# A change to a kernel

A Trainium2 kernel in Tile for eight cores. Each change is traced through the code before it is run; then its result is given, and at the end why.

## The inputs

From the reference program:

~~~python
D_MODEL = 2048
BATCH = 1
SEQ = 512
DEPTH = 1
SGU_WIDTH = D_MODEL // 2
SGU_CHUNK = 128
SGU_GROUPS = 8
SGU_GROUP_DIM = SGU_WIDTH // SGU_GROUPS
HY_WIDTH = D_MODEL // 2
HY_ORDER = 2
HY_SHORT = 3
HY_EMB = 33
HY_BANDS = (HY_EMB - 1) // 2
HY_FILTER_HIDDEN = 64
HY_DIRS = 2
HY_DECAY_TARGET = 1e-2
HY_FAST_DECAY = 0.3
HY_SLOW_DECAY = 1.5
HY_FILTER_INIT_SCALE = 0.05
N_BRANCHES = 2
D_FF = 4 * D_MODEL
IN_WIDTH = 2 * SGU_WIDTH + (HY_ORDER + 1) * HY_WIDTH + N_BRANCHES * D_MODEL
N_MOD = 6
DEEPNORM_ALPHA = (2.0 * DEPTH) ** 0.25
DEEPNORM_BETA = (8.0 * DEPTH) ** -0.25
LN_EPS = 1e-5
kernel_name = "hybrid_gmlp_hyena_deepnorm_adaln_block"
~~~

The reference program's inputs, by name, type and shape, before any split over the cores:

~~~text
x: bfloat16 [1, 512, 2048]
c: bfloat16 [1, 2048]
w_ada: bfloat16 [1, 2048, 12288]
b_ada: bfloat16 [1, 12288]
w_in: bfloat16 [1, 2048, 9216]
b_in: bfloat16 [1, 9216]
sgu_ln_g: bfloat16 [1, 1024]
sgu_ln_b: bfloat16 [1, 1024]
sgu_w: bfloat16 [1, 8, 128, 128]
sgu_b: bfloat16 [1, 8, 128]
hy_conv_w: bfloat16 [1, 3, 3072]
hy_conv_b: bfloat16 [1, 3072]
hy_w1: bfloat16 [1, 33, 64]
hy_b1: bfloat16 [1, 64]
hy_w2: bfloat16 [1, 64, 64]
hy_b2: bfloat16 [1, 64]
hy_freq: bfloat16 [1, 64]
hy_w3: bfloat16 [1, 64, 4096]
hy_skip: bfloat16 [1, 2, 1024]
w_branch_a: bfloat16 [1, 1024, 2048]
w_branch_b: bfloat16 [1, 1024, 2048]
w_o: bfloat16 [1, 2048, 2048]
b_o: bfloat16 [1, 2048]
ln1_g: bfloat16 [1, 2048]
ln1_b: bfloat16 [1, 2048]
w_m1: bfloat16 [1, 2048, 8192]
b_m1: bfloat16 [1, 8192]
w_m2: bfloat16 [1, 8192, 2048]
b_m2: bfloat16 [1, 2048]
ln2_g: bfloat16 [1, 2048]
ln2_b: bfloat16 [1, 2048]
~~~

## The kernel

This version passes the check below. Parts that the changes do not touch are left out, as marked.

~~~python
import math
from contextlib import contextmanager
import ml_dtypes
import numpy as np
import concourse.bass as bass
import concourse.tile as tile
from concourse import mybir
BF = mybir.dt.bfloat16
F32 = mybir.dt.float32
ACT = mybir.ActivationFunctionType
ALU = mybir.AluOpType
AX = mybir.AxisListType
GROUPS = [list(range(8))]
AXES = ("core_a", "core_b", "hbm")
L = 512
ALPHA = 2.0 ** 0.25
EPS = 1e-5
MAGIC = 1.5 * 2.0 ** 23
def input_shard_spec():
    return {
        "x": (None, None, AXES),
        "c": (None, AXES),
# ... lines 23 to 39 left out
def _split3(a):
    a = a.astype(np.float32)
    hi = a.astype(ml_dtypes.bfloat16)
    r = a - hi.astype(np.float32)
    mid = r.astype(ml_dtypes.bfloat16)
    lo = (r - mid.astype(np.float32)).astype(ml_dtypes.bfloat16)
    return hi, mid, lo
def _tiles(m):
    return np.ascontiguousarray(m.reshape(-1, 128, m.shape[1]).transpose(1, 0, 2))
def _constants():
    bf = ml_dtypes.bfloat16
    k = np.concatenate([np.arange(256), 511 - np.arange(256)]).astype(np.float64)
    t = np.arange(256, dtype=np.float64)
    lo = np.cos(np.pi / 512 * np.outer(t + 0.5, k + 0.5))
    hi = np.cos(np.pi / 512 * np.outer(511.5 - t, k + 0.5))
    fdft = np.stack([_tiles(lo + hi), _tiles(lo - hi)], 1).astype(bf)
    idft = np.stack([_tiles((lo + hi).T / 2), _tiles((lo - hi).T / 2)], 1).astype(bf)
    kdft = np.empty((128, 2, 2, 2, 256))
    sign = np.where(np.arange(256) % 2 == 0, 1.0, -1.0)
    for par in range(2):
        arg = np.pi / 512 * np.outer(2 * t + par, k[:256] + 0.5)
        kdft[:, 0, par] = _tiles(np.cos(arg))
        kdft[:, 1, par] = _tiles(-np.sin(arg) * sign)
    kdft = kdft.astype(bf)
    order = np.concatenate([np.arange(0, L, 2), np.arange(1, L, 2)])
    tl = np.linspace(0.0, 1.0, L, dtype=np.float32)[:, None]
    omega = (2.0 * math.pi * np.arange(L, dtype=np.float32)[:, None] / L).astype(np.float32)
    bands = np.linspace(1e-4, 15, 16, dtype=np.float32)[None, :]
    feats = np.concatenate([tl, np.cos(bands * omega), -np.sin(bands * omega)], -1).astype(np.float32)
    feats = np.stack([p.T for p in _split3(feats[order])], 1)
    lo, hi = math.log(1e-2) / 1.5, math.log(1e-2) / 0.3
    deltas = np.abs(np.linspace(lo, hi, 1024, dtype=np.float32))
    win = (np.exp(-tl * deltas) / 512.0).astype(bf)[order]
    eye = np.eye(128, dtype=np.float32)
    return dict(fdft=fdft, idft=idft, kdft=kdft, feats=np.ascontiguousarray(feats), win=win, eye=eye.astype(bf))
def kernel(tc, ins, outs):
    nc = tc.nc
    class Ordered:
        def __init__(self, eng, names):
            self.eng, self.names = eng, names
        def __getattr__(self, n):
            f = getattr(self.eng, n)
            if n not in self.names:
                return f
            return lambda *a, **k: tc.keep_in_program_order(f(*a, **k))
    v = Ordered(nc.vector, ("tensor_copy", "tensor_tensor", "tensor_scalar", "scalar_tensor_tensor", "tensor_reduce",
                            "reciprocal", "memset"))
    s = Ordered(nc.scalar, ("activation", "copy", "dma_start"))
    pe = Ordered(nc.tensor, ("matmul", "transpose"))
    K = {n: nc.inline_tensor(a, name="const_" + n) for n, a in _constants().items()}
    I = {n: a for n, a in ins.items()}
    out = outs[0]
    pid = nc.sync.partition_id()
    dma = Ordered(nc.sync, ("dma_start",)).dma_start
    with tc.sbuf_pool(name="sb", bufs=1) as sb, tc.psum_pool(name="ps", bufs=1) as pp:
        def T(shape, dt=F32, name=None, tag=None):
            return sb.tile(list(shape), dt, name=name, tag=tag or name)
        def acc(name):
            return pp.tile([128, 512], F32, name=name, tag="acc", bufs=3)
        def ch(name):
            return pp.tile([128, 512], F32, name=name, tag="ch", bufs=3)
        turn = [0]
        def any_acc(name):
            turn[0] += 1
            return (acc, ch)[turn[0] % 2](name)
        def sm(name, shape=(128, 512), dt=F32):
            return pp.tile(list(shape), dt, name=name, tag="sm", bufs=2)
        def pinned(ins):
            seen = nc.cur_bb.bb.instructions
            at = next(i for i in range(len(seen) - 1, -1, -1) if seen[i] is ins)
            prev = next((i for i in reversed(seen[:at]) if i.engine == ins.engine), None)
            if prev is not None:
                tc.add_manual_dep(ins, prev.name, mybir.DependencyInfo(mybir.DependencyClass.NoSync, mybir.DependencyReason.DATA),
                                  reason="program order")
        @contextmanager
        def block(outs_, n, name):
            with tc.collective(replica_groups=GROUPS, shared_outs=outs_, sems=n, stream=name) as cc:
                for sig in cc.barrier_signals:
                    pinned(sig)
                yield cc
        def send(cc, i, dst, src, sync, pat):
            inc = cc.remote_dma_broadcast_einops(dst, src, remote_sem=cc.sems[i], repeat=pat)
            pinned(cc.last_trigger.ins)
            cc.wait_inc(cc.sems[i], inc, acquire=[sync])
        def xchg(dst, src, pat, name):
            with block([dst], 1, name) as cc:
                send(cc, 0, dst, src, cc.shared_outs[0], pat)
        crow = T([2, 128], BF, "crow")
        s.dma_start(out=crow[:], in_=I["c"][0, :].rearrange("(a b) -> a b", b=128))
        eye = T([128, 128], BF, "eye")
        dma(out=eye[:], in_=K["eye"][:, :])
# ... lines 131 to 140 left out
        dma(out=w2r[:], in_=I["hy_w2"][0])
        badar = T([96, 128], BF, "badar")
        dma(out=badar[:], in_=I["b_ada"][0, :].rearrange("(a b) -> a b", b=128))
# ... lines 144 to 151 left out
        wina = T([128, 16 * 1152], BF, "wina", tag="RB")
        win = wina[:, 0:16 * 640].rearrange("p (k g c) -> p k g c", k=16, c=128)
        wgt = wina[:, 16 * 640:16 * 1152].rearrange("p (g k c) -> p g k c", g=2, c=256)
        wiv = I["w_in"][0]
        w5 = wiv[:, 0:5120].rearrange("d (g c) -> d g c", c=1024)
        w4 = wiv[:, 5120:9216].rearrange("(k p) (g c) -> p g k c", p=128, c=2048)
        KS = [2 * r + j for j in range(2) for r in range(8)]
        def load_win(k):
            dma(out=win[:, k], in_=w5[k * 128:(k + 1) * 128, :, bass.ds(pid * 128, 128)])
        w3 = T([64, 4, 128], BF, "w3", tag="a1")
        dma(out=w3[:], in_=I["hy_w3"][0].rearrange("h (g c) -> h g c", c=1024)[:, :, bass.ds(pid * 128, 128)])
        wind = T([128, 4, 128], BF, "wind", tag="a2")
        dma(out=wind[:], in_=K["win"][:, :].rearrange("(n p) c -> p n c", p=128)[:, :, bass.ds(pid * 128, 128)])
        skr = T([1, 2, 128], BF, "skr")
        dma(out=skr[:], in_=I["hy_skip"][:, :, :])
        load_win(KS[0])
        ct = T([128, 16384], BF, "ct")
        xall = ct[:, 0:8192].rearrange("p (r j f) -> p r j f", r=8, j=2)
        wo = ct[:, 8192:12288].rearrange("p (k c) -> p k c", c=256)
        gt = ct[:, 12288:14336].rearrange("p (n a c) -> p n a c", n=4, c=128)
        spec = ct[:, 14336:16384].rearrange("p (k i o c) -> p k i o c", k=4, i=2, o=2)
        et = T([128, 16384], BF, "et")
        kdft = et[:, 0:2048].rearrange("p (i a n f) -> p i a n f", i=2, a=2, n=2)
# ... lines 175 to 179 left out
        xto = T([128, 2, 512], BF, "xto")
        pxt = [sm(f"pxt{j}", (128, 512), BF) for j in range(2)]
        def transpose_x():
            for j in range(2):
                for n in range(4):
                    pe.transpose(pxt[j][:, n * 128:(n + 1) * 128], xt[:, n, j * 128:(j + 1) * 128], eye[:])
        ones = T([128, 128], BF, "ones")
# ... lines 187 to 189 left out
        pc = pp.tile([128, 2], BF, name="pc", tag="ch", bufs=3)
# ... lines 191 to 199 left out
        def sin_layer(p_in, b, nm):
            y = T([64, 512], F32, "sy" + nm, tag=f"q{b}")
            v.tensor_scalar(y[:], p_in, fb[:, 2:3], fb[:, b:b + 1], ALU.mult, ALU.add)
            n = T([64, 512], F32, "sn" + nm, tag="q2")
            v.tensor_scalar(n[:], y[:], MAGIC, MAGIC, ALU.add, ALU.subtract)
            v.tensor_tensor(y[:], y[:], n[:], ALU.subtract)
            return y
        def first_layer():
            pr0 = pp.tile([128, 4], BF, name="pr0", tag="ch", bufs=3)
# ... lines 209 to 221 left out
        def second_layer():
            s.activation(h1[:], y1s[0][:], ACT.Sin, scale=6.283185)
            pe.matmul(p2[0:64, :], w2[:], h1[:], start=True, stop=True)
        def modpart(lo, hi, wsl, nm, mid={}):
            n = hi - lo
            pm = any_acc("pm" + nm)
            for q in range(n):
                if q in mid:
                    mid[q]()
                for j in range(2):
                    pe.matmul(pm[:, q:q + 1], wsl(j, q), csil[:, j:j + 1], start=(j == 0), stop=(j == 1))
            part = T([128, n], F32, "mpart" + nm)
            s.copy(part[:], pm[:, 0:n])
            return part
        def modsum(al, lo, hi):
            v.tensor_reduce(mods[:, lo:hi], al.rearrange("p r f -> p f r"), AX.X, ALU.add)
            v.tensor_tensor(mods[:, lo:hi], mods[:, lo:hi], badc[:, lo:hi], ALU.add)
        pb = sm("pb", (128, 96), BF)
        badc = T([128, 96], F32, "badc")
        def bias():
            pe.transpose(pb[:], badar[:], eye[0:96, 0:96])
            v.tensor_copy(badc[:], pb[:])
        mpa = modpart(0, 32, lambda j, q: wada1[:, j, q * 128:(q + 1) * 128], "a", {16: first_layer})
        bias()
        second_layer()
        v.tensor_copy(win[0:1, 2:16:2, 0, 0:1], mpa[0:1, 0:7].unsqueeze(2))
        v.tensor_copy(win[0:1, 1:16:2, 0, 0:1], mpa[0:1, 0:8].unsqueeze(2))
        v.tensor_copy(kdft[0:1, 0, 0, 0, 0:1], mpa[0:1, 0:1])
        mala = T([128, 8, 32], F32, "mala", tag="mal")
        with block([mala[:], xall], 3, "in") as cc:
            send(cc, 0, mala[:], mpa[:], mala[:], "R p f -> S p R f")
            send(cc, 1, xall[:, :, 0, :], xto[:, 0, :], xall[:, :, 0, :], "R p f -> S p R f")
            modsum(mala[:], 0, 32)
            sc1p = T([128, 16], F32, "sc1p")
            v.tensor_scalar(sc1p[:], mods[:, 16:32], 1.0, None, ALU.add)
            y2 = sin_layer(p2[0:64, :], 1, "2")
            h2f = T([64, 512], BF, "h2f", tag="a4")
            s.activation(h2f[:], y2[:], ACT.Sin, scale=6.283185)
            v.tensor_copy(xto[:, 1, :], pxt[1][:])
            send(cc, 2, xall[:, :, 1, :], xto[:, 1, :], xall[:, :, 1, :], "R p f -> S p R f")
        small = []
        small.append(lambda: dma(out=rowsa[0:5, :], in_=bv[0:5120].rearrange("(g c) -> g c", c=1024)[:, bass.ds(pid * 128, 128)]))
        for t in range(3):
            small.append(lambda t=t: dma(out=rowsa[9 + 3 * t:12 + 3 * t, :],
                         in_=I["hy_conv_w"][0, t, :].rearrange("(g c) -> g c", c=1024)[:, bass.ds(pid * 128, 128)]))
        small.append(lambda: dma(out=rowsa[18:21, :], in_=I["hy_conv_b"][0, :].rearrange("(g c) -> g c", c=1024)[:, bass.ds(pid * 128, 128)]))
        vbr = T([1, 128], BF, "vbr")
        small.append(lambda: dma(out=vbr[:], in_=bv[1024:2048][bass.ds(pid * 128, 128)].unsqueeze(0)))
        for g in range(2):
            small.append(lambda g=g: dma(out=rowsa[5 + 2 * g:7 + 2 * g, :],
                         in_=bv[5120 + 2048 * g:7168 + 2048 * g][bass.ds(pid * 256, 256)].rearrange("(a b) -> a b", b=128)))
        small.append(lambda: dma(out=rowsb[0:1, :], in_=I["sgu_ln_g"][:, :]))
        small.append(lambda: dma(out=rowsb[1:3, :], in_=I["b_o"][0, :].rearrange("(a b) -> a b", b=128)))
        for j, n in ((24, "ln1_g"), (26, "ln1_b")):
            small.append(lambda j=j, n=n: dma(out=rowsb[j - 21:j - 19, :], in_=I[n][0, bass.ds(pid * 256, 256)].rearrange("(a b) -> a b", b=128)))
        small.append(lambda: dma(out=rowsb[7:15, :], in_=I["b_m1"][0, :].rearrange("(a b) -> a b", b=128)))
        sgw = T([128, 128], BF, "sgw")
        small.append(lambda: dma(out=sgw[:], in_=I["sgu_w"][0, 0]))
        lbrb = T([1, 128], BF, "lbrb")
        small.append(lambda: dma(out=lbrb[:], in_=I["sgu_ln_b"][:, :]))
        sbrb = T([1, 128], BF, "sbrb")
        small.append(lambda: dma(out=sbrb[:], in_=I["sgu_b"][0]))
        for k in KS[1:]:
            load_win(k)
            if k == KS[3]:
                dma(out=kdft, in_=K["kdft"][:, :, :, :, :])
            elif small:
                small.pop(0)()
        dma(out=fdft, in_=K["fdft"][:, :, :, :])
        dma(out=idft, in_=K["idft"][:, :, :, :])
        for g in range(2):
            for q in range(2):
                dma(out=wgt[:, g, 8 * q:8 * q + 8, :], in_=w4[:, g, 8 * q:8 * q + 8, bass.ds(pid * 256, 256)])
                if small:
                    small.pop(0)()
        while small:
            small.pop(0)()
        lrow = T([32, 128], BF, "lrow")
        dma(out=lrow[0:16, :], in_=I["ln1_g"][0, :].rearrange("(a b) -> a b", b=128))
        dma(out=lrow[16:32, :], in_=I["ln1_b"][0, :].rearrange("(a b) -> a b", b=128))
        dma(out=wba, in_=I["w_branch_a"][0].rearrange("(k p) c -> p k c", p=128))
        dma(out=wbb, in_=I["w_branch_b"][0].rearrange("(k p) c -> p k c", p=128))
        rt = T([128, 16384], BF, "rt")
        wada2 = rt[:].rearrange("p (b j c) -> p b j c", b=4, j=2)
        wm1 = rt[:].rearrange("p (b k c) -> p b k c", b=4, k=16)
        l2r = T([128, 3, 256], BF, "l2r")
        for i in range(4):
            dma(out=wada2[:, i], in_=wav[:, :, 4096 + i * 2048:6144 + i * 2048])
        def load_late():
            dma(out=wo, in_=I["w_o"][0].rearrange("(k p) c -> p k c", p=128))
            for j, n in enumerate(("ln2_g", "ln2_b", "b_m2")):
                dma(out=l2r[:, j, :], in_=I[n][:, :].to_broadcast([128, 256]))
        w3p = T([64, 2, 2, 128], BF, "w3p", tag="a3")
        v.tensor_tensor(w3p[:, 0], w3[:, 0:2], w3[:, 2:4], ALU.add)
        v.tensor_tensor(w3p[:, 1], w3[:, 0:2], w3[:, 2:4], ALU.subtract)
        def filt(n):
            p = (acc if n == 2 else sm)(f"pg{n}")
            pe.matmul(p[:], h2f[:, n * 128:(n + 1) * 128], w3p[:].rearrange("h a b c -> h (a b c)"), start=True, stop=True)
            v.tensor_tensor(gt[:, n], p[:].rearrange("p (a c) -> p a c", c=128),
                            wind[:, n, :].unsqueeze(1).to_broadcast([128, 4, 128]), ALU.mult)
            if n == 0:
                v.scalar_tensor_tensor(gt[0:1, 0, 0:2, :], skr[:], 1.0 / 512.0, gt[0:1, 0, 0:2, :], ALU.mult, ALU.add)
        xf = xall.rearrange("p r j f -> p (r j) f")
        def modulate(i):
            k = KS[i]
            v.tensor_scalar(xf[:, k, :], xf[:, k, :], sc1p[:, k:k + 1], mods[:, k:k + 1], ALU.mult, ALU.add)
        pacc = {g: (ch if g > 1 else acc)(f"pin{g}") for g in range(5)}
        def inproj(i):
            k = KS[i]
            for g in (2, 3, 4, 0):
                pe.matmul(pacc[g][:], win[:, k, g, :], xf[:, k, :], start=(i == 0), stop=(i == 15))
            for n in range(4):
                pe.matmul(pacc[1][:, n * 128:(n + 1) * 128], xf[:, k, n * 128:(n + 1) * 128], win[:, k, 1, :],
                          start=(i == 0 and n == 0), stop=False, skip_group_check=True)
        def spectrum(kt):
            ps = [sm(f"psp{kt}{a}") for a in range(2)]
            for a in range(2):
                for ri in range(2):
                    for n in range(2):
                        pe.matmul(ps[a][:, ri * 256:(ri + 1) * 256], kdft[:, ri, a, n, kt * 128:(kt + 1) * 128],
                                  gt[:, 2 * a + n, 2 * ri:2 * ri + 2, :].rearrange("p a c -> p (a c)"), start=(n == 0), stop=(n == 1))
            se = T([128, 512], F32, f"se{kt}", tag="q3")
            s.copy(se[:], ps[0][:])
            for a, op in ((0, ALU.add), (1, ALU.subtract)):
                v.tensor_tensor(spec[:, kt + 2 * a].rearrange("p a b c -> p (a b c)"), se[:], ps[1][:], op)
        for i in range(2):
            modulate(i)
        inproj(0)
        filt(0)
        filt(1)
        modulate(2)
        inproj(1)
        filt(2)
        modulate(3)
# ... lines 356 to 361 left out
        inproj(3)
        spectrum(1)
        for i in range(8, 16):
            modulate(i)
        for i in range(4, 16):
            inproj(i)
            if i == 13:
                cola = T([128, 21], F32, "cola")
                pra = sm("pra", (128, 21), BF)
                pe.transpose(pra[:], rowsa[:], eye[0:21, 0:21])
                v.tensor_copy(cola[:], pra[:])
        for n in range(4):
            pe.matmul(pacc[1][:, n * 128:(n + 1) * 128], ones[0:1, :], vbr[:], start=False, stop=(n == 3), skip_group_check=True)
        zc = T([128, 3, 512], BF, "zc", tag="SZ")
        zps = [T([128, 514], F32, f"zp{g}", tag=f"z{g}") for g in range(3)]
        c0s = [T([128, 512], F32, f"cv{g}", tag=("q0", "q1", "q4")[g]) for g in range(3)]
        for g in range(3):
            v.memset(zps[g][:, 0:1], 0.0)
            v.memset(zps[g][:, 513:514], 0.0)
        def conv_a(g):
            s.activation(zps[g][:, 1:513], pacc[2 + g][:], ACT.Identity, bias=cola[:, 2 + g:3 + g])
            s.activation(c0s[g][:], zps[g][:, 0:512], ACT.Identity, bias=cola[:, 18 + g:19 + g], scale=cola[:, 9 + g:10 + g])
        def conv_v(g):
            zp, c0 = zps[g], c0s[g]
            v.scalar_tensor_tensor(c0[:], zp[:, 1:513], cola[:, 12 + g:13 + g], c0[:], ALU.mult, ALU.add)
            v.scalar_tensor_tensor(zc[:, g, :], zp[:, 2:514], cola[:, 15 + g:16 + g], c0[:], ALU.mult, ALU.add)
        ut = T([128, 4, 128], BF, "ut0", tag="b0")
        x1t = T([128, 4, 128], BF, "x1t", tag="b1")
        def fold(src):
            eo = T([128, 2, 256], BF, f"eo{src}", tag=("b2", "b3")[src])
            v.tensor_tensor(eo[:, 0, :], zc[:, src, 0:256], zc[:, src, 511:255:-1], ALU.add)
            v.tensor_tensor(eo[:, 1, :], zc[:, src, 0:256], zc[:, src, 511:255:-1], ALU.subtract)
            return eo
        def tok_major(src, dst, eo):
            p = sm(f"pzt{src}", (128, 512), BF)
            for n in range(4):
                pe.transpose(p[:, n * 128:(n + 1) * 128], eo[:, n // 2, n % 2 * 128:n % 2 * 128 + 128], eye[:])
            v.tensor_copy(dst[:].rearrange("p n c -> p (n c)"), p[:])
# ... lines 400 to 411 left out
        def fill(n):
            for _ in range(n):
                next(steps, None)
# ... lines 415 to 425 left out
        vg = T([128, 4, 128], F32, "vg", tag="q5")
        vst = T([128, 8], F32, "vst")
        vsq = T([128, 128], F32, "vsq")
# ... lines 429 to 436 left out
        with block([vsa[:], yall[0], yall[1]], 3, "y") as cc:
            send(cc, 0, vsa[:], vst[:], vsa[:], "R p f -> S p R f")
            yfs = [T([128, 4, 128], BF, f"yf{i}", tag=("b3", "a1")[i]) for i in range(2)]
            def forward(o, u):
                pf = [ch(f"pf{o}{i}") for i in range(2)]
                for i in range(2):
                    for kt in range(4):
                        for n in range(2):
                            pe.matmul(pf[i][:, kt * 128:(kt + 1) * 128], fdft[:, i, n, kt * 128:(kt + 1) * 128], u[:, 2 * i + n, :],
                                      start=(n == 0), stop=(n == 1))
                return pf
            def product(o, pf):
                uc = pf[0][:].rearrange("p (k c) -> p k c", c=128)
                us = pf[1][:].rearrange("p (k c) -> p k c", c=128)
                kr = spec[:, :, 0, o, :]
                ki = spec[:, :, 1, o, :]
                tmp = [T([128, 4, 128], F32, f"ct{i}", tag=f"q{i}") for i in range(4)]
                v.tensor_tensor(tmp[0][:], uc, kr, ALU.mult)
                v.tensor_tensor(tmp[3][:], uc, ki, ALU.mult)
                v.tensor_tensor(tmp[1][:], us, ki, ALU.mult)
                v.tensor_tensor(yfs[0][:], tmp[0][:], tmp[1][:], ALU.subtract)
                v.tensor_tensor(tmp[2][:], us, kr, ALU.mult)
                v.tensor_tensor(yfs[1][:], tmp[2][:], tmp[3][:], ALU.add)
            pf = forward(0, ut)
            fill(4)
            tok_major(1, x1t, eo)
            product(0, pf)
            fill(13)
            pi = ch("pi0")
            for i in range(2):
                for n in range(2):
                    for kt in range(4):
                        c = (2 * i + n) * 128
                        pe.matmul(pi[:, c:c + 128], idft[:, i, kt, n * 128:(n + 1) * 128], yfs[i][:, kt, :], start=(kt == 0), stop=(kt == 3))
            ut1 = T([128, 4, 128], BF, "ut1", tag="b2")
            um = [T([128, 2, 256], F32, f"um{i}", tag=f"q{i}") for i in range(2)]
            pih = pi[:].rearrange("p (i c) -> p i c", i=2)
            xh = x1t[:].rearrange("p (i n) c -> p i (n c)", i=2)
            for i in range(2):
                v.tensor_tensor(um[i][:], pih, xh if i == 0 else xh[:, ::-1, :], ALU.mult)
            for i in range(2):
                v.tensor_tensor(ut1[:, 2 * i:2 * i + 2, :].rearrange("p n c -> p (n c)"), um[i][:, 0, :], um[i][:, 1, :], ALU.add)
            conv_v(2)
            prw = sm("prw", (128, 16), BF)
            pe.transpose(prw[:, 0:15], rowsb[:], eye[0:15, 0:15])
            colb = T([128, 15], F32, "colb")
            v.tensor_copy(colb[:], prw[:, 0:15])
            pwt = sm("pwt", (128, 128), BF)
            pe.transpose(pwt[:], sgw[:], eye[:])
            wsT = T([128, 128], BF, "wsT")
            v.tensor_copy(wsT[:], pwt[:])
            fill(7)
            pf = forward(1, ut1)
            product(1, pf)
            prs = sm("prs")
            pe.matmul(prs[0:1, 0:128], ones[:, 0:1], wsT[:], start=True, stop=True)
            rsr = T([1, 128], F32, "rsr", tag="vsq")
            v.tensor_copy(rsr[:], prs[0:1, 0:128])
            lbr = T([1, 128], F32, "lbr")
            v.tensor_copy(lbr[:], lbrb[:])
            fill(14)
            vs = T([128, 8], F32, "vs")
            v.tensor_reduce(vs[:], vsa[:].rearrange("p r f -> p f r"), AX.X, ALU.add)
            v.tensor_scalar(vs[:], vs[:], 1.0 / 1024.0, None, ALU.mult)
            vm2 = T([128, 4], F32, "vm2")
            v.tensor_tensor(vm2[:], vs[:, 0:4], vs[:, 0:4], ALU.mult)
            v.tensor_tensor(vm2[:], vs[:, 4:8], vm2[:], ALU.subtract)
            vr = T([128, 4], F32, "vr")
            v.tensor_scalar(vm2[:], vm2[:], EPS, None, ALU.add)
            s.activation(vm2[:], vm2[:], ACT.Sqrt)
            v.reciprocal(vr[:], vm2[:])
            vn = T([128, 4, 128], BF, "vn", tag="a2")
            for n in range(4):
                v.tensor_scalar(vn[:, n, :], vg[:, n, :], vs[:, n:n + 1], vr[:, n:n + 1], ALU.subtract, ALU.mult)
            pi = ch("pi1")
            for i in range(2):
                for kt in range(4):
                    pe.matmul(pi[:, i * 256:(i + 1) * 256], yfs[i][:, kt, :], idft[:, i, kt, :], start=(kt == 0), stop=(kt == 3))
            yb = T([128, 512], BF, "yb", tag="b4")
            di = T([128, 256], F32, "di", tag="q2")
            s.copy(di[:], pi[:, 256:512])
            sd = T([128, 2, 256], F32, "sd", tag="q3")
            v.tensor_tensor(sd[:, 0, :], pi[:, 0:256], di[:], ALU.add)
            v.tensor_tensor(sd[:, 1, :], pi[:, 0:256], di[:], ALU.subtract)
            v.tensor_tensor(yb[:, 0:256], sd[:, 0, :], zc[:, 2, 0:256], ALU.mult)
            v.tensor_tensor(yb[:, 511:255:-1], sd[:, 1, :], zc[:, 2, 511:255:-1], ALU.mult)
            prb = sm("prb")
            pe.matmul(prb[:, 0:128], lbr[:], rsr[:], start=True, stop=False)
            pe.matmul(prb[:, 0:128], ones[0:1, :], sbrb[:], start=False, stop=True)
            rb = T([128, 128], F32, "rb")
            v.tensor_copy(rb[:], prb[:, 0:128])
            pmx = sm("pmx")
            for n in range(4):
                pe.matmul(pmx[:, n * 128:(n + 1) * 128], vn[:, n, :], wsT[:], start=True, stop=True)
            mx = T([128, 4, 128], F32, "mx", tag="q4")
            v.scalar_tensor_tensor(mx[:], pmx[:].rearrange("p (n q) -> p n q", q=128), colb[:, 0:1],
                                   rb[:].unsqueeze(1).to_broadcast([128, 4, 128]), ALU.mult, ALU.add)
            ya = T([128, 512], BF, "ya", tag="a3")
            v.tensor_tensor(ya[:], mx[:].rearrange("p n q -> p (n q)"), uT[:], ALU.mult)
            send(cc, 1, yall[0], ya[:], yall[0], "R p f -> S p R f")
            send(cc, 2, yall[1], yb[:], yall[1], "R p f -> S p R f")
        fill(64)
        mpb = modpart(32, 80, lambda j, q: wada2[:, q // 16, j, q % 16 * 128:(q % 16 + 1) * 128], "b")
        malb = T([128, 8, 48], F32, "malb", tag="mal")
        mixall = ct[:, 0:8192].rearrange("p (h r j f) -> p h r j f", h=2, r=8, j=2)
# ... lines 542 to 548 left out
        def load_wm1(c):
            for q in range(2):
                dma(out=wm1[:, c, 8 * q:8 * q + 8, :], in_=m1v[:, 8 * q:8 * q + 8, c * 256:(c + 1) * 256])
        def bra(h):
            hs = slice(h * 256, (h + 1) * 256)
            for j in range(2):
                p = acc(f"pa{h}{j}")
                for k in range(8):
                    pe.matmul(p[:, 0:256], wba[:, k, j * 128:(j + 1) * 128], yall[0][:, k, hs], start=(k == 0), stop=(k == 7))
                v.tensor_tensor(ta[:, j, hs], p[:, 0:256], gates[0][j][:, hs], ALU.mult)
        lng = T([128, 32], F32, "lng")
        pidv = nc.vector.partition_id()
        own = T([128, 4, 2], F32, "own")
# ... lines 562 to 564 left out
        gbo = T([128, 2], F32, "gbo")
        with block([mixall, qall[:], stall[:], malg[:], malb[:]], 12, "mid") as cc:
# ... lines 567 to 571 left out
            for h in range(2):
                hs = slice(h * 256, (h + 1) * 256)
                for j in range(2):
# ... lines 575 to 579 left out
                    v.tensor_tensor(tb[:], p[:, 0:256], gates[1][j][:, hs], ALU.mult)
                    v.tensor_tensor(mix[:], tb[:], ta[:, j, hs], ALU.add)
                    send(cc, 2 * h + j, mixall[:, h, :, j, :], mix[:], mixall[:, h, :, j, :], "R p f -> S p R f")
                v.tensor_copy(wm1[0:1, h, 0:16:8, 0:1], mix[0:1, 0:2].unsqueeze(2))
                load_wm1(h)
                if h == 0:
                    bra(1)
            mpg = modpart(80, 96, lambda j, q: wada2[:, 3, j, q * 128:(q + 1) * 128], "g")
            send(cc, 10, malg[:], mpg[:], malg[:], "R p f -> S p R f")
            modsum(malb[:], 32, 80)
            for i in range(3):
                v.tensor_copy(own[:, i, :], mods[:, bass.ds(pidv * 2 + (32 + 16 * i), 2)])
            v.tensor_tensor(gbo[:], own[:, 0, :], colb[:, 1:3], ALU.mult)
            v.scalar_tensor_tensor(gown[:], own[:, 2, :], 1.0, colb[:, 3:5], ALU.add, ALU.mult)
            v.scalar_tensor_tensor(gall[:], mods[:, 64:80], 1.0, lng[:, 0:16], ALU.add, ALU.mult)
            v.scalar_tensor_tensor(ball[:], mods[:, 64:80], 1.0, lng[:, 16:32], ALU.add, ALU.mult)
            v.tensor_tensor(ball[:], ball[:], mods[:, 48:64], ALU.add)
            qf = qall[:, 0].rearrange("p r j f -> p (r j) f")
            v.tensor_copy(qf[:, :, 256], gall[:])
            v.tensor_copy(qf[:, :, 257], ball[:])
            r1 = T([128, 2, 512], F32, "r1", tag="RJ")
            rbf = T([128, 2, 512], BF, "rbf", tag="q4")
            rsq = T([128, 2, 512], BF, "rsq", tag="q5")
            def project(h, j):
                hs = slice(h * 256, (h + 1) * 256)
                q = T([128, 256], BF, f"qs{h}{j}", tag=("b4", "a3", "b2", "b3")[2 * h + j])
                p = any_acc(f"po{h}{j}")
                for i, k in enumerate(KS):
                    pe.matmul(p[:, 0:256], wo[:, k, j * 128:(j + 1) * 128], mixall[:, h, k // 2, k % 2, :], start=(i == 0), stop=(i == 15))
                t = T([128, 256], F32, f"tr{j}", tag=("a2", "a4")[j])
                s.activation(t[:], p[:, 0:256], ACT.Identity, bias=gbo[:, j:j + 1], scale=own[:, 0, j:j + 1])
                v.scalar_tensor_tensor(r1[:, j, hs], xto[:, j, hs], ALPHA, t[:], ALU.mult, ALU.add)
                s.activation(q[:], r1[:, j, hs], ACT.Copy, scale=gown[:, j:j + 1])
                v.tensor_copy(rbf[:, j, hs], r1[:, j, hs])
                s.activation(rsq[:, j, hs], r1[:, j, hs], ACT.Square)
                send(cc, 4 + 2 * h + j, qall[:, h, :, j, 0:256], q[:], qall[:, h, :, j, :], "R p f -> S p R f")
                if h == 1:
                    c = 2 + j
                    v.tensor_copy(wm1[0:1, c, 0:16:8, 0:1], q[0:1, 0:2].unsqueeze(2))
                    load_wm1(c)
            def sums(h):
                hs = slice(h * 256, (h + 1) * 256)
                pst = sm(f"pst{h}")
                for i, t in ((0, rbf), (1, rsq)):
                    for j in range(2):
# ... lines 625 to 633 left out
            project(1, 1)
            def up(h, f):
                n = 258 if h == 0 else 256
                p = any_acc(f"pm1{h}{f}")
                for i, k in enumerate(KS):
                    pe.matmul(p[:, 0:n], wm1[:, f // 2, k, f % 2 * 128:f % 2 * 128 + 128], qall[:, h, k // 2, k % 2, 0:n],
                              start=(i == 0), stop=(i == 15))
                return p
# ... lines 642 to 654 left out
        def stats(h):
            hs = slice(h * 256, (h + 1) * 256)
            ps = sm(f"pstb{h}")
            for i in range(2):
                pe.matmul(ps[:], ones[0:8, :], stall[:, h, i, :], start=(i == 0), stop=(i == 1))
            v.tensor_scalar(mub[:, hs], ps[:, 0:256], 1.0 / 2048.0, None, ALU.mult)
            v.tensor_tensor(var[:, hs], mub[:, hs], mub[:, hs], ALU.mult)
            v.scalar_tensor_tensor(var[:, hs], ps[:, 256:512], 1.0 / 2048.0, var[:, hs], ALU.mult, ALU.subtract)
            v.tensor_scalar(var[:, hs], var[:, hs], EPS, None, ALU.add)
            s.activation(std[:, hs], var[:, hs], ACT.Sqrt)
        def tok_scale(h):
            hs = slice(h * 256, (h + 1) * 256)
            pr2 = sm(f"pr2{h}")
            for n in range(2):
                pe.matmul(pr2[:, n:n + 1], rstd[0:1, h * 256 + n * 128:h * 256 + (n + 1) * 128], onesf[0:1, 0:1], start=True, stop=True)
            v.tensor_copy(rst2[:, 2 * h:2 * h + 2], pr2[:, 0:2])
            v.tensor_tensor(rst2[:, 2 * h:2 * h + 2], rst2[:, 2 * h:2 * h + 2], rst2[:, 2 * h:2 * h + 2], ALU.mult)
# ... lines 672 to 684 left out
        def g2_rows():
            pg2 = sm("pg2")
            for i in range(2):
                pe.matmul(pg2[:, 0:256], ones[:], dgh[:, i].rearrange("p j c -> p (j c)"), start=(i == 0), stop=(i == 1))
            v.tensor_copy(g2b[:], pg2[:, 0:256])
            v.tensor_tensor(gbm2[:], g2b[:], l2r[:, 2, :], ALU.mult)
        def residual(h, j):
            hs = slice(h * 256, (h + 1) * 256)
            v.tensor_tensor(r1[:, j, hs], r1[:, j, hs], mub[:, hs], ALU.subtract)
            v.tensor_tensor(r1[:, j, hs], r1[:, j, hs], rstd[:, hs], ALU.mult)
            v.tensor_scalar(x1[:, j, hs], r1[:, j, hs], lg[:, 0, j:j + 1], lg[:, 1, j:j + 1], ALU.mult, ALU.add)
        sall = [T([128, 8, 2], F32, f"sall{n}") for n in range(4)]
        with block(fall + [sall[0][:]], 17, "ffn") as cc:
            for h in range(2):
                hs = slice(h * 256, (h + 1) * 256)
                for f in range(8):
                    p = pm[h, f] if (h, f) in pm else up(h, f)
                    if f == 0:
                        pm[h, 1] = up(h, 1)
                        stats(h)
                    if h == 0:
                        v.tensor_scalar(gb[:, f, 0:1], p[:, 256:257], -1.0, None, ALU.mult)
                        v.tensor_tensor(gb[:, f, 1:2], p[:, 257:258], colb[:, 7 + f:8 + f], ALU.add)
                    a = T([128, 256], F32, f"fa{f % 2}", tag=("a2", "a4")[f % 2])
                    v.scalar_tensor_tensor(a[:], mub[:, hs], gb[:, f, 0:1], p[:, 0:256], ALU.mult, ALU.add)
                    v.scalar_tensor_tensor(a[:], std[:, hs], gb[:, f, 1:2], a[:], ALU.mult, ALU.add)
                    ft = T([128, 256], BF, f"ft{f}", tag=("b4", "a3", "b0", "b1")[f])[:] if f < 4 else ftb[:, f - 4, :]
                    if h == 0:
                        v.tensor_copy(wm2[0:1, f, 0, 0:1], a[0:1, 0:1])
                        dma(out=wm2[:, f], in_=m2v[:, f])
                    s.activation(a[:], a[:], ACT.Relu)
                    s.activation(ft, a[:], ACT.Square)
                    send(cc, 8 * h + f, fall[h][:, f], ft, fall[h][:, f], "R p f -> S p R f")
                    if f == 3:
# ... lines 719 to 729 left out
            def down(n):
                p = any_acc(f"pm2{n}")
                fo = fall[n // 2][:, :, :, (n % 2) * 128:(n % 2) * 128 + 128]
                for f in range(8):
                    for r in range(8):
                        pe.matmul(p[:, 0:256], fo[:, f, r, :], wm2[:, f, r, :], start=(f == 0 and r == 0), stop=(f == 7 and r == 7))
                    if n == 0 and f < 4:
                        px = sm(f"px1{f}", (128, 256), BF)
                        for j in range(2):
                            pe.transpose(px[:, j * 128:(j + 1) * 128], x1[:, j, f * 128:(f + 1) * 128], eye[:])
                        v.tensor_tensor(base[:, f, :], px[:], gbm2[:], ALU.add)
                r2 = T([128, 256], F32, f"r2_{n % 2}", tag=("gate10", "a0")[n % 2])
                s2 = T([128, 2], F32, f"s2_{n % 2}")
                r2s = T([128, 256], F32, f"r2s{n % 2}", tag=("gate11", "a1")[n % 2])
                v.scalar_tensor_tensor(r2[:], p[:, 0:256], rst2[:, n:n + 1], g2b[:], ALU.mult, ALU.mult)
                v.tensor_tensor(r2[:], r2[:], base[:, n, :], ALU.add)
                v.tensor_reduce(s2[:, 0:1], r2[:], AX.X, ALU.add)
                s.activation(r2s[:], r2[:], ACT.Square, accum_out=s2[:, 1:2])
                return r2, s2
            def norm(n, r2):
                m2 = T([128, 4], F32, f"m2_{n % 2}")
                v.tensor_reduce(m2[:, 0:2], sall[n][:].rearrange("p r f -> p f r"), AX.X, ALU.add)
                v.tensor_scalar(m2[:, 0:2], m2[:, 0:2], 1.0 / 2048.0, None, ALU.mult)
                v.tensor_tensor(m2[:, 2:3], m2[:, 0:1], m2[:, 0:1], ALU.mult)
                v.tensor_tensor(m2[:, 2:3], m2[:, 1:2], m2[:, 2:3], ALU.subtract)
                v.tensor_scalar(m2[:, 2:3], m2[:, 2:3], EPS, None, ALU.add)
                s.activation(m2[:, 2:3], m2[:, 2:3], ACT.Sqrt)
                v.reciprocal(m2[:, 3:4], m2[:, 2:3])
                v.scalar_tensor_tensor(r2[:], r2[:], m2[:, 0:1], l2r[:, 0, :], ALU.subtract, ALU.mult)
                yo = T([128, 256], BF, f"yo{n % 2}", tag=f"b{2 + n % 2}")
                v.scalar_tensor_tensor(yo[:], r2[:], m2[:, 3:4], l2r[:, 1, :], ALU.mult, ALU.add)
                return yo
            r2, s2 = down(0)
            send(cc, 16, sall[0][:], s2[:], sall[0][:], "R p f -> S p R f")
            yo = norm(0, r2)
        with block([oall[:]] + [sall[n][:] for n in range(1, 4)], 8, "out") as cc:
            for n in range(4):
                if n:
                    r2, s2 = down(n)
                    send(cc, n, sall[n][:], s2[:], sall[n][:], "R p f -> S p R f")
                    yo = norm(n, r2)
                send(cc, 4 + n, oall[:, n], yo[:], oall[:, n], "R p f -> S p R f")
                dma(out=out[0][n * 128:(n + 1) * 128, :], in_=oall[:, n].rearrange("p r c -> p (r c)"))
~~~

## The check

Each version is built for the chip and then run in the instruction-level simulator with its race detector on. The run must end, and the outputs must be finite and agree with the reference within bounds. A version can fail by a data race, a semaphore race, a deadlock, NaN or inf, wrong values, a read of memory that it has not written, or a refusal by the build. The simulator fills memory that was never written with NaN and refuses most reads of bytes that still belong to an earlier tile. Tile gives a tile its slot at its first write; tiles of one tag take their slots in the order in which the code first writes them, while other ready work may be reordered; a deadlock over slots is found when the kernel is built. The race detector takes semaphore waits and drains, with what follows from them, as order. Queue order serves between TensorE's matmuls and transposes, except in the row-tile case below; on another engine it does not order a compute instruction's write after an earlier compute instruction's read, whatever the distance. It also counts as data races, when nothing orders them, two engines on one PSUM bank and 32-partition quadrant, reads included; two matmuls from different row tiles of one tiling mode into one bank and quadrant; and two Pool instructions in which different Q7 cores both read or both write the same 16 partitions, the cores being counted from each operand's start partition. A wait on an engine's compute instruction covers its earlier compute instructions. Most reads of SBUF or PSUM bytes last written under another tensor's name are refused, padding included.

## Change 1, to the kernel above

~~~diff
--- before.py
+++ after.py
@@ -85,6 +85,7 @@
     v = Ordered(nc.vector, ("tensor_copy", "tensor_tensor", "tensor_scalar", "scalar_tensor_tensor", "tensor_reduce",
                             "reciprocal", "memset"))
     s = Ordered(nc.scalar, ("activation", "copy", "dma_start"))
+    pool = Ordered(nc.gpsimd, ("tensor_scalar", "tensor_tensor"))
     pe = Ordered(nc.tensor, ("matmul", "transpose"))
     K = {n: nc.inline_tensor(a, name="const_" + n) for n, a in _constants().items()}
     I = {n: a for n, a in ins.items()}
@@ -159,12 +160,8 @@
         def load_win(k):
             dma(out=win[:, k], in_=w5[k * 128:(k + 1) * 128, :, bass.ds(pid * 128, 128)])
         w3 = T([64, 4, 128], BF, "w3", tag="a1")
-        dma(out=w3[:], in_=I["hy_w3"][0].rearrange("h (g c) -> h g c", c=1024)[:, :, bass.ds(pid * 128, 128)])
         wind = T([128, 4, 128], BF, "wind", tag="a2")
-        dma(out=wind[:], in_=K["win"][:, :].rearrange("(n p) c -> p n c", p=128)[:, :, bass.ds(pid * 128, 128)])
         skr = T([1, 2, 128], BF, "skr")
-        dma(out=skr[:], in_=I["hy_skip"][:, :, :])
-        load_win(KS[0])
         ct = T([128, 16384], BF, "ct")
         xall = ct[:, 0:8192].rearrange("p (r j f) -> p r j f", r=8, j=2)
         wo = ct[:, 8192:12288].rearrange("p (k c) -> p k c", c=256)
@@ -244,13 +241,15 @@
         mpa = modpart(0, 32, lambda j, q: wada1[:, j, q * 128:(q + 1) * 128], "a", {16: first_layer})
         bias()
         second_layer()
-        v.tensor_copy(win[0:1, 2:16:2, 0, 0:1], mpa[0:1, 0:7].unsqueeze(2))
+        v.tensor_copy(win[0:1, 0:16:2, 0, 0:1], mpa[0:1, 0:8].unsqueeze(2))
         v.tensor_copy(win[0:1, 1:16:2, 0, 0:1], mpa[0:1, 0:8].unsqueeze(2))
         v.tensor_copy(kdft[0:1, 0, 0, 0, 0:1], mpa[0:1, 0:1])
+        v.tensor_copy(w3[0:1, 0, 0:1], mpa[0:1, 0:1])
+        v.tensor_copy(wind[0:1, 0, 0:1], mpa[0:1, 0:1])
         mala = T([128, 8, 32], F32, "mala", tag="mal")
         with block([mala[:], xall], 3, "in") as cc:
+            send(cc, 1, xall[:, :, 0, :], xto[:, 0, :], xall[:, :, 0, :], "R p f -> S p R f")
             send(cc, 0, mala[:], mpa[:], mala[:], "R p f -> S p R f")
-            send(cc, 1, xall[:, :, 0, :], xto[:, 0, :], xall[:, :, 0, :], "R p f -> S p R f")
             modsum(mala[:], 0, 32)
             sc1p = T([128, 16], F32, "sc1p")
             v.tensor_scalar(sc1p[:], mods[:, 16:32], 1.0, None, ALU.add)
@@ -267,6 +266,12 @@
         small.append(lambda: dma(out=rowsa[18:21, :], in_=I["hy_conv_b"][0, :].rearrange("(g c) -> g c", c=1024)[:, bass.ds(pid * 128, 128)]))
         vbr = T([1, 128], BF, "vbr")
         small.append(lambda: dma(out=vbr[:], in_=bv[1024:2048][bass.ds(pid * 128, 128)].unsqueeze(0)))
+        sgw = T([128, 128], BF, "sgw")
+        small.append(lambda: dma(out=sgw[:], in_=I["sgu_w"][0, 0]))
+        lbrb = T([1, 128], BF, "lbrb")
+        small.append(lambda: dma(out=lbrb[:], in_=I["sgu_ln_b"][:, :]))
+        sbrb = T([1, 128], BF, "sbrb")
+        small.append(lambda: dma(out=sbrb[:], in_=I["sgu_b"][0]))
         for g in range(2):
             small.append(lambda g=g: dma(out=rowsa[5 + 2 * g:7 + 2 * g, :],
                          in_=bv[5120 + 2048 * g:7168 + 2048 * g][bass.ds(pid * 256, 256)].rearrange("(a b) -> a b", b=128)))
@@ -275,15 +280,13 @@
         for j, n in ((24, "ln1_g"), (26, "ln1_b")):
             small.append(lambda j=j, n=n: dma(out=rowsb[j - 21:j - 19, :], in_=I[n][0, bass.ds(pid * 256, 256)].rearrange("(a b) -> a b", b=128)))
         small.append(lambda: dma(out=rowsb[7:15, :], in_=I["b_m1"][0, :].rearrange("(a b) -> a b", b=128)))
-        sgw = T([128, 128], BF, "sgw")
-        small.append(lambda: dma(out=sgw[:], in_=I["sgu_w"][0, 0]))
-        lbrb = T([1, 128], BF, "lbrb")
-        small.append(lambda: dma(out=lbrb[:], in_=I["sgu_ln_b"][:, :]))
-        sbrb = T([1, 128], BF, "sbrb")
-        small.append(lambda: dma(out=sbrb[:], in_=I["sgu_b"][0]))
-        for k in KS[1:]:
+        for k in KS:
             load_win(k)
-            if k == KS[3]:
+            if k == KS[1]:
+                dma(out=w3[:], in_=I["hy_w3"][0].rearrange("h (g c) -> h g c", c=1024)[:, :, bass.ds(pid * 128, 128)])
+                dma(out=wind[:], in_=K["win"][:, :].rearrange("(n p) c -> p n c", p=128)[:, :, bass.ds(pid * 128, 128)])
+                dma(out=skr[:], in_=I["hy_skip"][:, :, :])
+            elif k == KS[3]:
                 dma(out=kdft, in_=K["kdft"][:, :, :, :, :])
             elif small:
                 small.pop(0)()
@@ -312,8 +315,9 @@
             for j, n in enumerate(("ln2_g", "ln2_b", "b_m2")):
                 dma(out=l2r[:, j, :], in_=I[n][:, :].to_broadcast([128, 256]))
         w3p = T([64, 2, 2, 128], BF, "w3p", tag="a3")
-        v.tensor_tensor(w3p[:, 0], w3[:, 0:2], w3[:, 2:4], ALU.add)
-        v.tensor_tensor(w3p[:, 1], w3[:, 0:2], w3[:, 2:4], ALU.subtract)
+        def w3_sums():
+            v.tensor_tensor(w3p[:, 0], w3[:, 0:2], w3[:, 2:4], ALU.add)
+            v.tensor_tensor(w3p[:, 1], w3[:, 0:2], w3[:, 2:4], ALU.subtract)
         def filt(n):
             p = (acc if n == 2 else sm)(f"pg{n}")
             pe.matmul(p[:], h2f[:, n * 128:(n + 1) * 128], w3p[:].rearrange("h a b c -> h (a b c)"), start=True, stop=True)
@@ -346,6 +350,7 @@
                 v.tensor_tensor(spec[:, kt + 2 * a].rearrange("p a b c -> p (a b c)"), se[:], ps[1][:], op)
         for i in range(2):
             modulate(i)
+        w3_sums()
         inproj(0)
         filt(0)
         filt(1)
@@ -365,6 +370,23 @@
             modulate(i)
         for i in range(4, 16):
             inproj(i)
+            if i == 14:
+                wsT = T([128, 128], BF, "wsT")
+                pwt = sm("pwt", (128, 128), BF)
+                pe.transpose(pwt[:], sgw[:], eye[:])
+                v.tensor_copy(wsT[:], pwt[:])
+            if i == 15:
+                prs = sm("prs")
+                pe.matmul(prs[0:1, 0:128], ones[:, 0:1], wsT[:], start=True, stop=True)
+                rsr = T([1, 128], F32, "rsr", tag="vsq")
+                v.tensor_copy(rsr[:], prs[0:1, 0:128])
+                lbr = T([1, 128], F32, "lbr")
+                v.tensor_copy(lbr[:], lbrb[:])
+                prb = sm("prb")
+                pe.matmul(prb[:, 0:128], lbr[:], rsr[:], start=True, stop=False)
+                pe.matmul(prb[:, 0:128], ones[0:1, :], sbrb[:], start=False, stop=True)
+                rb = T([128, 128], F32, "rb")
+                v.tensor_copy(rb[:], prb[:, 0:128])
             if i == 13:
                 cola = T([128, 21], F32, "cola")
                 pra = sm("pra", (128, 21), BF)
@@ -450,13 +472,17 @@
                 us = pf[1][:].rearrange("p (k c) -> p k c", c=128)
                 kr = spec[:, :, 0, o, :]
                 ki = spec[:, :, 1, o, :]
-                tmp = [T([128, 4, 128], F32, f"ct{i}", tag=f"q{i}") for i in range(4)]
+                tmp = [T([128, 4, 128], BF, f"ct{i}", tag=f"q{i}") for i in range(4)]
                 v.tensor_tensor(tmp[0][:], uc, kr, ALU.mult)
                 v.tensor_tensor(tmp[3][:], uc, ki, ALU.mult)
                 v.tensor_tensor(tmp[1][:], us, ki, ALU.mult)
                 v.tensor_tensor(yfs[0][:], tmp[0][:], tmp[1][:], ALU.subtract)
                 v.tensor_tensor(tmp[2][:], us, kr, ALU.mult)
                 v.tensor_tensor(yfs[1][:], tmp[2][:], tmp[3][:], ALU.add)
+            t2 = [T([128, 512], F32, f"cvt{i}", tag=f"z{i}") for i in range(2)]
+            for i in range(2):
+                pool.tensor_scalar(t2[i][:], zps[2][:, 1 + i:513 + i], cola[:, 14 + 3 * i:15 + 3 * i], None, ALU.mult)
+                pool.tensor_tensor(zc[:, 2, :] if i else c0s[2][:], c0s[2][:], t2[i][:], ALU.add)
             pf = forward(0, ut)
             fill(4)
             tok_major(1, x1t, eo)
@@ -469,31 +495,20 @@
                         c = (2 * i + n) * 128
                         pe.matmul(pi[:, c:c + 128], idft[:, i, kt, n * 128:(n + 1) * 128], yfs[i][:, kt, :], start=(kt == 0), stop=(kt == 3))
             ut1 = T([128, 4, 128], BF, "ut1", tag="b2")
-            um = [T([128, 2, 256], F32, f"um{i}", tag=f"q{i}") for i in range(2)]
+            um = [T([128, 2, 256], BF, f"um{i}", tag=f"q{i}") for i in range(2)]
             pih = pi[:].rearrange("p (i c) -> p i c", i=2)
             xh = x1t[:].rearrange("p (i n) c -> p i (n c)", i=2)
             for i in range(2):
                 v.tensor_tensor(um[i][:], pih, xh if i == 0 else xh[:, ::-1, :], ALU.mult)
             for i in range(2):
                 v.tensor_tensor(ut1[:, 2 * i:2 * i + 2, :].rearrange("p n c -> p (n c)"), um[i][:, 0, :], um[i][:, 1, :], ALU.add)
-            conv_v(2)
             prw = sm("prw", (128, 16), BF)
             pe.transpose(prw[:, 0:15], rowsb[:], eye[0:15, 0:15])
             colb = T([128, 15], F32, "colb")
             v.tensor_copy(colb[:], prw[:, 0:15])
-            pwt = sm("pwt", (128, 128), BF)
-            pe.transpose(pwt[:], sgw[:], eye[:])
-            wsT = T([128, 128], BF, "wsT")
-            v.tensor_copy(wsT[:], pwt[:])
             fill(7)
             pf = forward(1, ut1)
             product(1, pf)
-            prs = sm("prs")
-            pe.matmul(prs[0:1, 0:128], ones[:, 0:1], wsT[:], start=True, stop=True)
-            rsr = T([1, 128], F32, "rsr", tag="vsq")
-            v.tensor_copy(rsr[:], prs[0:1, 0:128])
-            lbr = T([1, 128], F32, "lbr")
-            v.tensor_copy(lbr[:], lbrb[:])
             fill(14)
             vs = T([128, 8], F32, "vs")
             v.tensor_reduce(vs[:], vsa[:].rearrange("p r f -> p f r"), AX.X, ALU.add)
@@ -507,7 +522,7 @@
             v.reciprocal(vr[:], vm2[:])
             vn = T([128, 4, 128], BF, "vn", tag="a2")
             for n in range(4):
-                v.tensor_scalar(vn[:, n, :], vg[:, n, :], vs[:, n:n + 1], vr[:, n:n + 1], ALU.subtract, ALU.mult)
+                pool.tensor_scalar(vn[:, n, :], vg[:, n, :], vs[:, n:n + 1], vr[:, n:n + 1], ALU.subtract, ALU.mult)
             pi = ch("pi1")
             for i in range(2):
                 for kt in range(4):
@@ -520,11 +535,6 @@
             v.tensor_tensor(sd[:, 1, :], pi[:, 0:256], di[:], ALU.subtract)
             v.tensor_tensor(yb[:, 0:256], sd[:, 0, :], zc[:, 2, 0:256], ALU.mult)
             v.tensor_tensor(yb[:, 511:255:-1], sd[:, 1, :], zc[:, 2, 511:255:-1], ALU.mult)
-            prb = sm("prb")
-            pe.matmul(prb[:, 0:128], lbr[:], rsr[:], start=True, stop=False)
-            pe.matmul(prb[:, 0:128], ones[0:1, :], sbrb[:], start=False, stop=True)
-            rb = T([128, 128], F32, "rb")
-            v.tensor_copy(rb[:], prb[:, 0:128])
             pmx = sm("pmx")
             for n in range(4):
                 pe.matmul(pmx[:, n * 128:(n + 1) * 128], vn[:, n, :], wsT[:], start=True, stop=True)
@@ -590,6 +600,9 @@
             for i in range(3):
                 v.tensor_copy(own[:, i, :], mods[:, bass.ds(pidv * 2 + (32 + 16 * i), 2)])
             v.tensor_tensor(gbo[:], own[:, 0, :], colb[:, 1:3], ALU.mult)
+            xb = [T([128, 512], F32, f"xb{j}", tag=f"q{2 + j}") for j in range(2)]
+            for j in range(2):
+                v.tensor_scalar(xb[j][:], xto[:, j, :], ALPHA, gbo[:, j:j + 1], ALU.mult, ALU.add)
             v.scalar_tensor_tensor(gown[:], own[:, 2, :], 1.0, colb[:, 3:5], ALU.add, ALU.mult)
             v.scalar_tensor_tensor(gall[:], mods[:, 64:80], 1.0, lng[:, 0:16], ALU.add, ALU.mult)
             v.scalar_tensor_tensor(ball[:], mods[:, 64:80], 1.0, lng[:, 16:32], ALU.add, ALU.mult)
@@ -606,9 +619,7 @@
                 p = any_acc(f"po{h}{j}")
                 for i, k in enumerate(KS):
                     pe.matmul(p[:, 0:256], wo[:, k, j * 128:(j + 1) * 128], mixall[:, h, k // 2, k % 2, :], start=(i == 0), stop=(i == 15))
-                t = T([128, 256], F32, f"tr{j}", tag=("a2", "a4")[j])
-                s.activation(t[:], p[:, 0:256], ACT.Identity, bias=gbo[:, j:j + 1], scale=own[:, 0, j:j + 1])
-                v.scalar_tensor_tensor(r1[:, j, hs], xto[:, j, hs], ALPHA, t[:], ALU.mult, ALU.add)
+                v.scalar_tensor_tensor(r1[:, j, hs], p[:, 0:256], own[:, 0, j:j + 1], xb[j][:, hs], ALU.mult, ALU.add)
                 s.activation(q[:], r1[:, j, hs], ACT.Copy, scale=gown[:, j:j + 1])
                 v.tensor_copy(rbf[:, j, hs], r1[:, j, hs])
                 s.activation(rsq[:, j, hs], r1[:, j, hs], ACT.Square)
@@ -701,6 +712,7 @@
                     p = pm[h, f] if (h, f) in pm else up(h, f)
                     if f == 0:
                         pm[h, 1] = up(h, 1)
+                        pm[h, 2] = up(h, 2)
                         stats(h)
                     if h == 0:
                         v.tensor_scalar(gb[:, f, 0:1], p[:, 256:257], -1.0, None, ALU.mult)
@@ -744,29 +756,32 @@
                 v.scalar_tensor_tensor(r2[:], p[:, 0:256], rst2[:, n:n + 1], g2b[:], ALU.mult, ALU.mult)
                 v.tensor_tensor(r2[:], r2[:], base[:, n, :], ALU.add)
                 v.tensor_reduce(s2[:, 0:1], r2[:], AX.X, ALU.add)
-                s.activation(r2s[:], r2[:], ACT.Square, accum_out=s2[:, 1:2])
+                s.activation(r2s[:], r2[:], ACT.Square, scale=2048.0 ** -0.5, accum_out=s2[:, 1:2])
                 return r2, s2
             def norm(n, r2):
                 m2 = T([128, 4], F32, f"m2_{n % 2}")
                 v.tensor_reduce(m2[:, 0:2], sall[n][:].rearrange("p r f -> p f r"), AX.X, ALU.add)
-                v.tensor_scalar(m2[:, 0:2], m2[:, 0:2], 1.0 / 2048.0, None, ALU.mult)
-                v.tensor_tensor(m2[:, 2:3], m2[:, 0:1], m2[:, 0:1], ALU.mult)
-                v.tensor_tensor(m2[:, 2:3], m2[:, 1:2], m2[:, 2:3], ALU.subtract)
-                v.tensor_scalar(m2[:, 2:3], m2[:, 2:3], EPS, None, ALU.add)
+                v.scalar_tensor_tensor(m2[:, 2:3], m2[:, 0:1], 1.0 / 2048.0 ** 2, m2[:, 0:1], ALU.mult, ALU.mult)
+                v.scalar_tensor_tensor(m2[:, 2:3], m2[:, 1:2], EPS, m2[:, 2:3], ALU.add, ALU.subtract)
                 s.activation(m2[:, 2:3], m2[:, 2:3], ACT.Sqrt)
+                v.tensor_scalar(m2[:, 0:1], m2[:, 0:1], 1.0 / 2048.0, None, ALU.mult)
+                v.scalar_tensor_tensor(r2[:], r2[:], m2[:, 0:1], l2r[:, 0, :], ALU.subtract, ALU.mult)
                 v.reciprocal(m2[:, 3:4], m2[:, 2:3])
-                v.scalar_tensor_tensor(r2[:], r2[:], m2[:, 0:1], l2r[:, 0, :], ALU.subtract, ALU.mult)
                 yo = T([128, 256], BF, f"yo{n % 2}", tag=f"b{2 + n % 2}")
                 v.scalar_tensor_tensor(yo[:], r2[:], m2[:, 3:4], l2r[:, 1, :], ALU.mult, ALU.add)
                 return yo
             r2, s2 = down(0)
             send(cc, 16, sall[0][:], s2[:], sall[0][:], "R p f -> S p R f")
             yo = norm(0, r2)
-        with block([oall[:]] + [sall[n][:] for n in range(1, 4)], 8, "out") as cc:
+        with block([oall[:]] + [sall[n][:] for n in range(1, 4)], 9, "out") as cc:
             for n in range(4):
                 if n:
                     r2, s2 = down(n)
                     send(cc, n, sall[n][:], s2[:], sall[n][:], "R p f -> S p R f")
                     yo = norm(n, r2)
-                send(cc, 4 + n, oall[:, n], yo[:], oall[:, n], "R p f -> S p R f")
-                dma(out=out[0][n * 128:(n + 1) * 128, :], in_=oall[:, n].rearrange("p r c -> p (r c)"))
+                for h in range(1 if n < 3 else 2):
+                    ps = slice(0, 128) if n < 3 else slice(64 * h, 64 * h + 64)
+                    send(cc, 4 + n + h, oall[ps, n], yo[ps, :], oall[ps, n], "R p f -> S p R f")
+                for h in range(1 if n < 3 else 2):
+                    ps = slice(0, 128) if n < 3 else slice(64 * h, 64 * h + 64)
+                    dma(out=out[0][n * 128 + ps.start:n * 128 + ps.stop, :], in_=oall[ps, n].rearrange("p r c -> p (r c)"))
~~~

### Trace

1. Hunks, in the diff's order.
- `pool` wraps `nc.gpsimd` for `tensor_scalar` and `tensor_tensor`.
- The loads of `w3` (tag a1), `wind` (a2), `skr` and `win[:, KS[0]]` leave the early part.
- Marker copies now cover `win` k = 0, `w3` and `wind`.
- In block "in", send 1 precedes send 0.
- The `small` list is reordered, and the KS loop covers all 16 k and takes the moved loads.
- The `w3p` sums become `w3_sums()`, called after two `modulate` calls.
- `wsT`, `rsr`, `lbr` and `rb`, with banks `pwt`, `prs` and `prb` (tag sm), move into the inproj loop at i = 14 and 15.
- `tmp` and `um` become bf16.
- `conv_v(2)` becomes four Pool instructions with `t2` on tags z0 and z1, and `vn` moves to Pool.
- `xb` (q2, q3) replaces `tr`.
- `pm[h, 2]` is computed early.
- The scaling in `norm` changes.
- Block "out" has 9 semaphores, and the last send is split by partition.

2. Moved loads. Is everything written before it is read? `win[0:1, 0:16:2, 0, 0:1]` names 8 elements, and `mpa[0:1, 0:8]` supplies 8. The odd copy names 1, 3, ..., 15, also 8. In the loop, k = KS[0] = 0 is loaded and one `small` is popped. At KS[1] = 2 `w3`, `wind` and `skr` follow. At KS[3] = 6 `kdft` follows, and the last trip is k = 15. Each load overwrites the whole slice that its marker touched, a write after a write within one tile, which Tile orders. `modulate(0)`, `modulate(1)` and `w3_sums()` precede `filt(0)`, the first reader of `w3p`, `wind` and `skr`. The marker views `w3[0:1, 0, 0:1]` and `mpa[0:1, 0:1]` are both [1, 1]. Complete.

3. Does `small` lose an item? It has 1 + 3 + 1 + 1 + 3 + 2 + 1 + 1 + 2 + 1 = 16. The KS loop pops 14 (16 less KS[1] and KS[3]), and the `wgt` loop pops the other two. `while small` would catch any remainder. `sgw`, `lbrb` and `sbrb` are items 7 to 9, issued before `wsT` is formed.

4. Send order in "in". Semaphores 0 and 1 stay separate, each waited for with its own `inc`. Every core runs the same order. `xto[:, 0, :]` is filled in left-out lines, but nothing stood between the two sends before, so its write still precedes. `modsum` reads `mala` after send 0's wait. No cycle appears.

5. Chain at i = 14, 15. Tag sm has two banks: `pra`, `pwt`, `prs`, `prb` in turn. `prs` takes `pra`'s bank after `v.tensor_copy(cola[:], pra[:])`; `prb` takes `pwt`'s after the `wsT` copy. Both evacuations precede in program order and depend on nothing later. Does `rsr` on tag "vsq" collide with `vsq`? The order is now `rsr` first, `vsq` second, as the printed `vsq` tile call follows the loop. `rsr`'s last reader is the first `prb` matmul, so the slot frees without help from `vsq`'s writer. Could the `start=True` of `prb` clear the open `pacc` sums? The Trainium skill's PSUM page bounds the zero region to the one 2 KiB bank, and `prb` is a different bank. The chain's two `prb` matmuls both contract one row at partition 0, so both sit on the first row tile.

6. bf16 temporaries. `uc` and `us` are the single PSUM input of each instruction, the other being `spec` in SBUF; the `um` products likewise have `pih` in PSUM and `xh` in SBUF. The outputs are SBUF bf16 and plain elementwise, so no reduction accumulates in bf16. Each product gains a relative rounding of about 2^-9, comparable with `spec` and `yfs`, which are bf16 already. A modest error remains, whose weight against the bound cannot be computed here.

7. `conv_v(2)` on Pool. The removed code used columns 12 + 2 = 14 over `1:513`, then 15 + 2 = 17 over `2:514`. The loop gives i = 0: `1:513`, `14:15`; i = 1: `2:514`, `17:18`. The sums go to `c0s[2]`, then to `zc[:, 2, :]`: the same formula. All operands are SBUF tiles, which matters since GpSimd has no PSUM access. Does the second Pool instruction read stale bytes from another core? The skill's GPSIMD page warns that consecutive Pool instructions are not a barrier across cores. Here every operand starts at partition 0 over 128 partitions, so each core reads only what it wrote, and Tile records the tile dependency besides.

8. Slots z0 and z1. `t2[0]` waits for `zps[0]`, last read by `conv_v(0)`; `t2[1]` for `zps[1]`. The folds that feed `ut` and `eo` need both convolutions, and neither needs `t2`. The calls of `conv_a(2)` and the first two `conv_v` are in left-out lines; the printed lines show only that `pi0` must later find a free ch bank. The 512 columns fit in slots of 514. `zc[:, 2]` is read by the `yb` products through a cross-engine dependency.

9. `vn` on Pool takes two [128, 1] pointer scalars, `vs` and `vr`, both F32, so the shared dtype holds. `vg` is an SBUF tile. The Pool work waits for `vsa`, whose send is issued earlier; sends 1 and 2 depend on `vn` only through `pmx`, `mx` and `ya`. The order is acyclic even if triggers shared the Pool queue.

10. `xb`. The old value was ALPHA·x + (p·own + gbo); the new one is p·own + (ALPHA·x + gbo). `gbo` is written on the line above. q2 and q3 were last held by `di` and `sd` in the printed lines; these are consumed in block "y". `xb` lives to `project(1, 1)`. Left-out lines around `sums` might name q2 or q3; the printed ones do not.

11. `pm[h, 2]`. At h = 0, f = 0 the live banks are those of f = 0, 1 and 2, out of six alternating ones. `up(0, 2)` reads `wm1[:, 1]`, loaded in the h = 1 trip of the mix loop. For h = 1, f = 2 the tile six turns earlier is about `up(0, 4)`, already consumed by VectorE. At f = 2 the `in pm` test reuses the tile, and f = 3 and f = 7 go through the usual choice. No circular wait forms.

12. `norm`. ScalarE applies scale before the function, so the accumulator holds the sum of x²/2048. Over eight ranks this is E[x²]. (m·2048^-2)·m is the squared mean, and (E[x²] + EPS) − mean² is the variance plus EPS. The later write to column 0 does not touch column 2, which ScalarE reads. `reciprocal` still precedes `yo`.

13. Last send. Indices are n = 1 to 3, then 4, 5, 6, and 7, 8 for n = 3: the maximum 8 fits 9. Rows are 384 to 447 and 448 to 511, with partitions 0 to 63 and 64 to 127. Source and destination slices match, and the two halves are disjoint. Each `wait_inc` acquires its own half before that half's output DMA reads. The `inc` comes from the call, so a different transfer shape is not tied to a hard-coded count. Whether the helper accepts a start at partition 64 is not shown.

14. No printed line yields a fault. The riskiest new access is the Pool reuse of z0 and z1, closed by the `conv_v` reads that must precede `fold`; next is the 64-partition broadcast, closed by its own semaphore and acquire. The forecast is a pass, with residual doubt over left-out tag users, rounding and the split send.

Verdict before the run: it passes the check (chance of passing: 75 in 100).

### Result

The version passed the check.

## Why change 1 passed

A near version was refused by the build:

~~~text
ValueError: I-630: Engine Pool is invalid for TensorScalarPtr instruction. Must be DVE. A scalar_tensor_tensor runs only on the Vector engine (DVE), and the compiler refuses the program. Use nc.vector.scalar_tensor_tensor
~~~

From that version to this one:

~~~diff
--- before.py
+++ after.py
@@ -86,5 +86,5 @@
                             "reciprocal", "memset"))
     s = Ordered(nc.scalar, ("activation", "copy", "dma_start"))
-    pool = Ordered(nc.gpsimd, ("tensor_scalar", "scalar_tensor_tensor"))
+    pool = Ordered(nc.gpsimd, ("tensor_scalar", "tensor_tensor"))
     pe = Ordered(nc.tensor, ("matmul", "transpose"))
     K = {n: nc.inline_tensor(a, name="const_" + n) for n, a in _constants().items()}
@@ -404,5 +404,5 @@
             s.activation(zps[g][:, 1:513], pacc[2 + g][:], ACT.Identity, bias=cola[:, 2 + g:3 + g])
             s.activation(c0s[g][:], zps[g][:, 0:512], ACT.Identity, bias=cola[:, 18 + g:19 + g], scale=cola[:, 9 + g:10 + g])
-        def conv_v(g, v=v):
+        def conv_v(g):
             zp, c0 = zps[g], c0s[g]
             v.scalar_tensor_tensor(c0[:], zp[:, 1:513], cola[:, 12 + g:13 + g], c0[:], ALU.mult, ALU.add)
@@ -480,5 +480,8 @@
                 v.tensor_tensor(tmp[2][:], us, kr, ALU.mult)
                 v.tensor_tensor(yfs[1][:], tmp[2][:], tmp[3][:], ALU.add)
-            conv_v(2, pool)
+            t2 = [T([128, 512], F32, f"cvt{i}", tag=f"z{i}") for i in range(2)]
+            for i in range(2):
+                pool.tensor_scalar(t2[i][:], zps[2][:, 1 + i:513 + i], cola[:, 14 + 3 * i:15 + 3 * i], None, ALU.mult)
+                pool.tensor_tensor(zc[:, 2, :] if i else c0s[2][:], c0s[2][:], t2[i][:], ALU.add)
             pf = forward(0, ut)
             fill(4)
~~~

The place that broke in the near version is the short convolution of the third group (`g = 2`), whose last two taps move from VectorE to GpSimd. The near version called `conv_v(2, pool)`, so both `scalar_tensor_tensor` lines of `conv_v` went to Pool. The build answered "Engine Pool is invalid for TensorScalarPtr instruction. Must be DVE". That rule comes from the message.

The passing lines split each fused step in two. `pool.tensor_scalar(t2[i][:], ...)` multiplies by column 14, then 17, of `cola`. `pool.tensor_tensor(zc[:, 2, :] if i else c0s[2][:], c0s[2][:], t2[i][:], ALU.add)` adds. This is the same sum, with plain operations that the build accepted on Pool. The wrapper's names change from `scalar_tensor_tensor` to `tensor_tensor`, and `conv_v` loses its engine parameter, so its remaining calls use `v`.

Every operand is an SBUF tile, as GpSimd requires by the skill's PSUM page. Each starts at partition 0 and spans 128 partitions, so, of what a Pool instruction wrote, a Q7 core reads only partitions that it wrote itself; `cola`, `zps[2]` and the first `c0s[2]` come from other engines. The run on the simulator passed; a run on a chip is not run.

The trace in hindsight. The forecast was right. Step 7 covers the lines that were repaired: it recomputed columns 14 and 17, the two windows, the SBUF operands and the common start partition. Its "each core reads only what it wrote" holds only for what Pool wrote: ScalarE wrote `zps[2]` and the first `c0s[2]`. Step 9 is false on send 2, which ships `yb`, formed from `sd` and `zc[:, 2, :]`: of sends 1 and 2 only send 1 depends on `vn` by data.

Step 7 did not ask whether each operation exists on Pool, which is what refused the near version; step 14 ranked the z0 and z1 reuse highest instead.

Step 8 (calls of `conv_a` and the first two `conv_v`), step 10 (lines around `sums`) and step 11 ("about up(0, 4)") rested partly on left-out lines. The pass settles for the check the doubts over rounding, tag users and the broadcast starting at partition 64.

To carry over. When a VectorE operation is moved to GpSimd, check first that the instruction itself is allowed there: the build refuses `scalar_tensor_tensor` on Pool, while `tensor_scalar` followed by `tensor_tensor` was accepted. Then check that the operands are in SBUF, and at which partitions they start, since the Q7 cores are counted from each operand's start partition.
